# A change to a kernel

A Trainium2 kernel in raw Bass. Each change is traced through the code before it is run; then its result is given, and at the end why.

## The inputs

From the reference program:

~~~python
D_MODEL = 1024
BATCH = 1
SEQ = 256
DEPTH = 1
HEAD_DIM = 64
MIX_WIDTH = D_MODEL
FOX_WIDTH = MIX_WIDTH // 2
SB_WIDTH = MIX_WIDTH - FOX_WIDTH
N_FOX_HEADS = FOX_WIDTH // HEAD_DIM
N_SB_HEADS = SB_WIDTH // HEAD_DIM
IN_PROJ_WIDTH = 3 * FOX_WIDTH + 3 * SB_WIDTH + N_FOX_HEADS
Q_BLOCK = 128
N_MEM = 256
N_XATTN_HEADS = 4
XATTN_HEAD_DIM = D_MODEL // N_XATTN_HEADS
N_GROUPS = 4
EXPERTS_PER_GROUP = 4
N_EXPERTS = N_GROUPS * EXPERTS_PER_GROUP
TOP_K_IN_GROUP = 2
D_FF_EXPERT = D_MODEL // 4
EPS = 1e-6
DEPTH_2 = 2
GRID_W = 64
CTX_LEN = 256
F_GROUPS = 4
F_GROUP_DIM = D_MODEL // 16
F_WIDTH = F_GROUPS * F_GROUP_DIM
M_HEADS = 4
M_HEAD_DIM = 3 * D_MODEL // 32
M_WIDTH = M_HEADS * M_HEAD_DIM
M_CHUNK = 64
K_CONV = 5
A_HEADS = 4
A_NOPE = 64
A_ROPE = 32
A_V = 3 * D_MODEL // 32
A_WIDTH = A_HEADS * A_V
Q_LORA = D_MODEL // 4
KV_LORA = D_MODEL // 8
ROPE_THETA = 10000.0
MLP_HIDDEN = 4 * D_MODEL
MIX_WIDTH_2 = F_WIDTH + M_WIDTH + A_WIDTH
_drawn_inputs = setup_inputs
def setup_inputs(seed=0):
    out = dict(first_inputs(seed))
    for name, value in second_inputs(seed + 1).items():
        if name != "x":
            out[name + "_2"] = value
    return out
def setup_inputs(seed=0):
    import zlib
    import numpy as np
    out = dict(_drawn_inputs(seed))
    spreads = {}
    factors = {'norm_fox_out': 2.827,
     'norm_sb_out': 2.868,
     'norm_xattn': 8.0,
     'norm_mem': 8.0,
     'norm_ffn': 3.016,
     'b_router_group': 64.0,
     'b_router_expert': 6.702,
     'norm_final': 2.692,
     'g_norm1_2': 8.0,
     'g_norm2_2': 4.611,
     'g_mlstm_2': 27.814,
     'g_q_norm_2': 8.0,
     'g_kv_norm_2': 8.0}
    for name, (base, spread) in spreads.items():
        noise = np.random.default_rng([zlib.crc32(name.encode()), seed]).standard_normal(out[name].shape)
        drawn = base * np.exp(spread * noise) if base else spread * noise
        out[name] = __import__('jax').numpy.asarray(drawn.astype(out[name].dtype))
    for name, factor in factors.items():
        out[name] = (out[name] * factor).astype(out[name].dtype)
    return out
~~~

## The kernel

This version passes the check below. Parts that the changes do not touch are left out, as marked.

~~~python
from contextlib import ExitStack
import numpy as np
import concourse.bass as bass
from concourse import mybir
F32 = mybir.dt.float32
F32R = mybir.dt.float32r
ALU = mybir.AluOpType
ACT = mybir.ActivationFunctionType
AX_X = mybir.AxisListType.X
P = 128
D = 1024
KT = D // P
# ... lines 13 to 19 left out
MH = 4
MD = 96
RD = 32
# ... lines 23 to 33 left out
LAYER_PIECES = 1 + N_IN2 + N_OUT2 + N_UPDN
# ... lines 35 to 43 left out
S_L = S_MOE + N_MOE
# ... lines 45 to 51 left out
for _l in range(NL):
# ... lines 53 to 65 left out
for _l in range(NL):
# ... lines 67 to 71 left out
LOOPED = ("n1_1", "fin2")
# ... lines 73 to 80 left out
for _l in range(NL):
# ... lines 82 to 100 left out
OUT_NORMS = [_name for _name, _, _ in NORM_LIST if _name not in V_N and _name not in ("fin1", "ctx")]
def value_count(name, step):
    return V_AT[name] + (_HEAD_STEPS.index(step) if name.startswith("y_") else step) + 1
def normed(name):
    if name == "xattn":
        return JOBS.emptied(JOBS.number("xq", 3))
# ... lines 107 to 133 left out
for _i, (_kind, _n) in enumerate(SEQ + [(None, 0)]):
# ... lines 135 to 166 left out
MOD_LATE = MOD_OUT2 + 6
# ... lines 168 to 174 left out
UNITS = [("fox", h, None) for h in range(NF)] + [("xat", h, None) for h in range(NX)]
for _l in range(NL):
    if _l == 0:
        UNITS += [(f"mctx{_l}", h, None) for h in range(MH)]
    UNITS += [(f"mlat{_l}", h, q) for h in range(MH) for q in range(TB)]
UNIT0 = {}
for _i, _u in enumerate(UNITS):
    UNIT0.setdefault(_u[0], _i)
class Jobs:
    def __init__(self):
        self.first, self.engines, self.counted = {}, [], []
    def add(self, phase, count, engine, counted=True):
        self.first[phase] = len(self.engines)
        self.engines += [engine] * count
        self.counted += [counted] * count
    def number(self, phase, j=0):
        return self.first[phase] + j
    def full(self, n):
# ... lines 193 to 198 stand in the diff
JOBS = Jobs()
for _phase, _count, _engine in [("qk", 8, "act"), ("v", 4, "act"), ("xkv", 8, "act"), ("out1", 4, "dve"),
                                ("xq", 4, "dve"), ("xo", 4, "dve")]:
    JOBS.add(_phase, _count, _engine)
# ... lines 203 to 215 stand in the diff
        def S(name):
            if name not in sems:
                sems[name] = stack.enter_context(nc.semaphore(name))
            return sems[name]
        base = (nc.sbuf_base + 31) // 32 * 32
        top = [0]
        def at(name, shape, off, dtype=F32):
            n = int(np.prod(shape[1:]))
            return nc.alloc_sbuf_tensor_at(name, list(shape), dtype, offset=base + 4 * off)
# ... lines 225 to 232 left out
        uh = at("uh", [P, KT, 2 * T], uh_at, F32R)
# ... lines 234 to 258 left out
        w0 = take(16464)
# ... lines 260 to 281 left out
        hidh = at("hidh", [P, 2, T], w0 + 4608, F32R)
        hidl = at("hidl", [P, 2, T], w0 + 5120, F32R)
        pick = at("pick", [P, TB, 3 * P], w0 + 5632, F32R)
        place = at("place", [P, 3, T], w0 + 6400, F32R)
        count_up = at("count_up", [P, 3 * P], w0 + 7168)
# ... lines 287 to 293 stand in the diff
        hq = at("hq", [P, 4, MD], w0 + 3072)
        hy = at("hy", [P, 4, MD], w0 + 3456)
        qc = at("qc", [P, 6, 512], w0 + 4160)
        qc3 = at("qc3", [MD, 2, 512], w0 + 7232)
        mv = at("mv", [P, 4, MH, MD + 1], w0 + 8256)
        mo = at("mo", [P, 3, 512], w0 + 9808)
# ... lines 300 to 305 left out
        cq = at("cq", [P, 2, 512], w0 + 14416)
        ckv = at("ckv", [P, 512], w0 + 15440)
        kr = at("kr", [MD, 512], w0 + 15952)
# ... lines 309 to 320 left out
        rows = [rows_buf[32 * d:32 * d + MH] for d in range(2)]
        pair = [stack.enter_context(nc.psum_tensor(f"pair{i}", [P, 1024], F32)) for i in range(4)]
        bank = [pair[i // 2][:, 512 * (i % 2):512 * (i % 2) + 512] for i in range(8)]
# ... lines 324 to 341 left out
        def tab(name, rows=P):
            a, n = COL[name]
            return table[0:rows, a:a + n]
# ... lines 345 to 347 left out
        ident, ones = tab("ident"), tab("ones")
        row_ident = [ident[32 * d:32 * d + MH, 32 * d:32 * d + MH] for d in range(2)]
        m_ge = tab("m_ge").rearrange("p (k t) -> p k t", k=2)
        rt_bank = bank[JOBS.number("moe_y", 3) % 4]
        gate_banks = [bank[6], bank[JOBS.number("moe_y", 2) % 4]]
        turn_banks = [bank[JOBS.number("moe_y", j) % 4] for j in range(3)] + [bank[6], bank[7], bank[5], bank[4]]
# ... lines 354 to 356 left out
        slots = route[:, 64:82].rearrange("p (g c) -> p g c", g=3)
# ... lines 358 to 374 left out
        def sm_parts(i):
            kind, _, q = UNITS[i]
# ... lines 377 to 395 left out
        def full(eng, phase, j=0):
            n = JOBS.number(phase, j)
            eng.wait_ge(S("job_full"), JOBS.full(n))
            return bank[n % 4]
        def emptied(ins, engine):
            ins.then_inc(S(f"job_emptied_{engine}"), 1)
        def wait_emptied(eng, phase, j):
            sem, count = JOBS.emptied(JOBS.number(phase, j))
            eng.wait_ge(S(sem), count)
# ... lines 405 to 439 left out
        def _(sp):
# ... lines 441 to 461 left out
            for t, (g, j) in enumerate(MOE_ORDER):
# ... lines 463 to 481 left out
        def _(pool):
# ... lines 483 to 505 left out
            pool.wait_ge(S("job_full"), JOBS.full(JOBS.number("v", 3)))
# ... lines 507 to 509 left out
            pool.wait_ge(S("job_full"), JOBS.full(JOBS.number("xkv", 7)))
# ... lines 511 to 514 left out
            load_w(in_w[1], MOD_IN + 1, MOD_IN)
            sem, count = JOBS.emptied(JOBS.number("moe_y", 3))
            pool.wait_ge(S(sem), count)
            load_c([in_c[:, k, :] for k in range(2)])
            pool.wait_ge(S("conv_sum"), 2)
# ... lines 520 to 525 stand in the diff
                if l == 0 and h == 3:
                    pool.wait_ge(S("ml_e"), 8)
                cols = lin_cols(l)
                pool.dma_start(rb(l, h, k, cols), ml_dram[l, :, h, cols].rearrange("(o d) t -> o d t", o=1)
# ... lines 530 to 535 stand in the diff
                pool.wait_ge(S("rows_out"), 32 * (l + 1))
                pool.wait_ge(S("gcol_full"), 2 * l + 2)
                for k in range(2):
                    row_load(l, 2, k)
                pool.wait_ge(S("job_full"), JOBS.full(JOBS.number(f"va_{l}", 3)))
# ... lines 541 to 547 left out
                sem, count = JOBS.emptied(JOBS.number(f"mo_{l}", 2))
                pool.wait_ge(S(sem), count)
                for t in range(3):
                    to = slice(RD * t, RD * (t + 1))
                    pool.tensor_copy(qc3[to, 0, :], qc[MD:P, t, :]).then_inc(S("qc_moved"), 1)
                    pool.tensor_copy(qc3[to, 1, cols], qc[MD:P, 3 + t, cols]).then_inc(S("qc_moved"), 1)
                    pool.tensor_copy(mo3[to, cols], mo[MD:P, t, cols]).then_inc(S("mo_moved"), 1)
# ... lines 555 to 559 left out
                for j in range(2):
                    pool.wait_ge(S("u_l"), U_AT[f"y_{l}"] + MH + j + 1)
                    for q in range(4):
                        for dst, src in ((uh, yfh), (ul, yfl)):
                            pool.tensor_copy(dst[MD:P, 4 * j + q, cols],
                                             src[32 * q:32 * q + 32, j, cols]).then_inc(S("y_moved"), 1)
                if l + 1 < NL:
                    pool.wait_ge(S("job_full"), JOBS.full(JOBS.number(f"out_{l}", 0)))
# ... lines 568 to 573 left out
        def _(act):
# ... lines 575 to 577 left out
            def hi_part(s, in_count, used):
                act.wait_ge(S(f"piece_in{s}"), in_count)
                act.wait_ge(S("piece_used"), used)
                act.activation(wh[:, s, :], ring[:, s, :], ACT.Copy).then_inc(S("w_hi"), 1)
            def split(to):
                while hi_at[0] <= min(to, hi_end[0] - 1):
# ... lines 584 to 588 left out
                    act.activation(part_of(wh, n), staged(n), ACT.Copy).then_inc(S("w_hi"), 1)
# ... lines 590 to 614 left out
            def round_u(name, i, parts, ready=None):
                sem, count = ready or ("u_v", value_count(name, i))
                act.wait_ge(S(sem), count)
                for hi, v, bias in parts:
                    if bias is None:
                        last = act.activation(hi, v, ACT.Copy)
# ... lines 621 to 623 left out
            def round_tiles(name, cols, steps=8):
                for k in range(steps):
                    j = k + (4 if name == "sb" else 0)
                    round_u(name, k, [(uh[:, j, cols], uv[:, j, cols], None)])
# ... lines 628 to 638 left out
            def transposed(i):
# ... lines 640 to 643 left out
                act.activation(probT[i % 2][:, 0:n], bank[6][:, 0:n], ACT.Copy).then_inc(S("sm_pt"), 1)
# ... lines 645 to 740 left out
            for c in range(8):
                act.wait_ge(S("turned_full"), c + 1)
                act.activation(tok_chunk(uh if c < 4 else ul, c % 4), turn_banks[c][:, :].rearrange("p (a t) -> p a t", a=2),
                               ACT.Copy).then_inc(S("turned"), 1)
# ... lines 745 to 758 left out
            def gathered(f):
                act.wait_ge(S("xg_full"), f + 1)
                act.activation(xgh[:, f, :], bank[6 + f % 2][:, 0:3 * P], ACT.Copy).then_inc(S("xg_hi"), 1)
            def crowd_out(g):
                act.wait_ge(S("crowd_y"), g)
                act.activation(xgh[:, :, crowd(g)], pair[3][:, :].rearrange("p (f t) -> p f t", f=KT),
                               ACT.Copy).then_inc(S("crowd_y_hi"), 1)
            for i, (kind, n) in enumerate(SEQ):
                x, last = eg[:, i % 2, :], FRONT[i][-1]
                if kind == "unit":
# ... lines 769 to 771 left out
                    if i == 0:
                        act.wait_ge(S("gate_full"), 1)
                        for j in range(2):
                            act.activation(gates[:, 2 * j:2 * j + 2, :], gate_banks[j][:, :].rearrange("p (a t) -> p a t", a=2),
                                           ACT.Copy).then_inc(S("gate_set"), 1)
# ... lines 777 to 782 left out
                    act.activation(hidh[:, i % 2, :], x, ACT.Copy).then_inc(S("moe_hi"), 1)
# ... lines 784 to 791 left out
                act.activation(x, bank[4 + i % 2][:, 0:T], ACT.Silu, scale=slots[:, g - 1, 4:5]).then_inc(S("crowd_silu"), 1)
# ... lines 793 to 797 left out
                act.activation(hidh[:, i % 2, :], bank[4 + i % 2][:, 0:T], ACT.Copy).then_inc(S("crowd_hi"), 1)
# ... lines 799 to 801 left out
            def round_ctx(k):
                round_u("c1_0", k, [(uh[:, k, CTX], uv[:, k, CTX], modv[:, 2 * k + 1:2 * k + 2])])
# ... lines 804 to 824 left out
            def round_mod(l, k2):
                first = l * 48 + (0 if k2 == 0 else 24)
                name = f"n{k2 + 1}_{l}"
                for k in range(KT):
                    parts = []
                    for which, cols in ((0, LAT), (1, CTX)):
# ... lines 831 to 833 left out
                        parts.append((uh[:, k, cols], uv[:, k, cols], modv[:, c:c + 1]))
                    round_u(name, k, parts)
            for l in range(NL):
                cols = lin_cols(l)
                n = cols.stop - cols.start
                p0 = S_L + l * LAYER_PIECES + 1
# ... lines 840 to 842 left out
                for j in range(6):
                    split(p0 + j + AHEAD)
                    if l == 0 and j == 1:
                        for t in range(4):
                            square("fin1", t, res[:, 2 * t:2 * t + 2, LAT], P, 512)
                    if l == 0 and j == 5:
                        root("fin1", P, T, D, sq[:, 2, 0:T])
                    if j in (2, 3):
                        log1p_rows(rows[j - 2][:, 1, :], rows[j - 2][:, 2, :], "ml_f", 2 * l + j - 1, "ml_ln")
                    b = full(act, f"mqk_{l}", j)
                    if j >= 3 and l:
                        last = act.activation(qkp[:, j, 1, 2:258], b[:, 0:T], ACT.Copy)
# ... lines 855 to 872 stand in the diff
                    act.activation(qc[:, j, cc], qc[:, j, cc], ACT.Silu).then_inc(S("conv_done"), 1)
                act.preload_act_table_set("natural_log_exp_and_others")
                for j in range(2):
                    split(p0 + 13 + j + AHEAD)
                    b = full(act, f"cq_{l}", j)
                    emptied(act.activation(cq[:, j, cols], b[:, 0:n], ACT.Copy), "act")
                split(p0 + 15 + AHEAD)
                b = full(act, f"ckv_{l}", 0)
                emptied(act.activation(ckv[:, :], b[:, :], ACT.Copy), "act")
                wait_emptied(act, f"ckv_{l}", 0)
                if l == 0:
                    for j in range(2):
                        square("cq_0", j, cq[:, j, :], P, 512)
                else:
                    square("cq_1", 0, cq[:, :, LAT], P, 512)
                for j in range(2):
                    split(p0 + 16 + j + AHEAD)
                    b = full(act, f"pf_{l}", j)
                    if l == 0 and j == 0:
                        act.wait_ge(S("mod_used"), MOD_OUT2)
                    emptied(act.activation(pf[:, j, cols], b[:, 0:n], ACT.Copy), "act")
                for d in range(2):
# ... lines 895 to 897 left out
                    act.activation(gcol[:, d, :, :], bank[4 + d][:, 0:16].rearrange("p (a b) -> p a b", a=4),
                                   ACT.Copy).then_inc(S("gcol_in"), 1)
                def spectrum(s, phase):
                    sc = slice(cols.start + s * T, cols.start + (s + 1) * T)
                    for ft in range(2):
                        b = full(act, f"{phase}{s}_{l}", ft)
                        if phase == "fa":
                            last = act.activation(fa[:, ft, :, :], b[:, :].rearrange("p (a t) -> p a t", a=2), ACT.Copy)
                        else:
                            last = act.activation(yf[:, ft, sc], b[:, 0:T], ACT.Copy)
                        emptied(last, "act")
# ... lines 909 to 918 left out
                for h in range(MH):
                    b = full(act, f"uq_{l}", h)
                    emptied(act.activation(qa[:, h, cols], b[0:MD, 0:n], ACT.Copy, scale=MD ** -0.5), "act")
                for h in range(MH):
                    b = full(act, f"kn_{l}", h)
                    emptied(act.activation(ka[0:64, h, :], b[0:64, :], ACT.Copy), "act")
                for j in range(4):
                    b = full(act, f"va_{l}", j)
                    emptied(act.activation(va[:, j, :], b[:, 0:384], ACT.Copy), "act")
# ... lines 928 to 933 left out
                def round_y(i):
                    if i < MH:
                        round_u(f"y_{l}", i, [(uh[0:MD, i, cols], ya[:, i, cols], None)],
                                ("sm_out", UNIT0[f"mlat{l}"] + TB * (i + 1)))
                    else:
                        j = i - MH
                        round_u(f"y_{l}", i, [(yfh[:, j, cols], yf[:, j, cols], None)],
                                JOBS.emptied(JOBS.number(f"fy1_{l}" if l == 0 else f"fy0_{l}", j)))
                def head_round(h):
                    round_u(f"y_{l}", MH + 2 + h, [(uh[0:MD, MH + h, cols], gate_of(h)[:, cols], None)])
# ... lines 944 to 952 left out
                def head_scale(h):
                    if h:
                        act.wait_ge(S("ml_turned"), l * MH + h)
                    for q in qts:
                        last = act.activation(hy[:, q, :], hq[:, q, :], ACT.Copy, scale=hroot[:, q:q + 1])
                    last.then_inc(S("ml_y"), 1)
                def exps(h, kb):
                    t = 4 * (l * MH + h) + kb
                    for d in range(2):
                        if kb >= 2 or l == 0:
                            act.wait_ge(S("ml_arg"), ml_args(l, h, kb, d))
                        else:
                            act.wait_ge(S(f"rb_in{h}_{kb}"), 16 * (l + 1))
# ... lines 966 to 1044 left out
        def _(pe):
# ... lines 1046 to 1052 left out
            def claim(phase, j=0):
                n = JOBS.number(phase, j)
                if n >= 4:
                    sem, count = JOBS.emptied(n - 4)
                    pe.wait_ge(S(sem), count)
                return bank[n % 4]
# ... lines 1059 to 1070 left out
            def prod_t(o, n, c0, w, xh, xl, start, stop, **flags):
                h, lo = (x[:, n % RING, c0:c0 + w] for x in (wh, wl))
                mm(o, xh, h, start=start, stop=False, **flags)
                mm(o, xh, lo, start=False, stop=False, **flags)
                return mm(o, xl, h, start=False, stop=stop, **flags)
            def finish(ins):
                ins.then_inc(S("job_full"), 1)
# ... lines 1078 to 1080 left out
            def norm(name, p, n):
# ... lines 1082 to 1090 left out
                slots = [3] if name in LOOPED or steps == 1 else [3, (steps - 1) % 2]
# ... lines 1092 to 1416 left out
            def crowd_down(i):
# ... lines 1418 to 1422 left out
                for m in range(2):
                    parts(BACK[i][m])
                    x = slice(m * P, (m + 1) * P)
                    for c in range(2):
                        last = prod_t(bank[6 + c], BACK[i][m], c * 512, 512, hidh[:, i % 2, x], hidl[:, i % 2, x],
# ... lines 1428 to 1466 left out
            for l in range(NL):
                cols = lin_cols(l)
                n = cols.stop - cols.start
                p0 = S_L + l * LAYER_PIECES + 1
                if l:
                    norm(f"n1_{l}", P, 2 * T)
                def tiles_of(phase, j, p, width, cc):
                    b = claim(phase, j)
                    w = cc.stop - cc.start
                    parts(p)
                    for k in range(KT):
                        last = prod(b[0:width, 0:w], p, k, uh[:, k, cc], ul[:, k, cc], k == 0, k == KT - 1, m=width)
                    finish(last)
                if l == 0:
                    outs = [(lambda: bank[4], P, "ml_g_full"), (lambda: claim("mqk_0", 0), P, "job_full"),
                            (lambda: claim("mqk_0", 1), P, "job_full")]
                    parts(p0 - 1)
                    pe.wait_ge(S("w_lo"), p0 + 2)
                    def half(ready, cc, j, k):
                        o, m, _ = outs[j]
                        pe.wait_ge(S("u_l"), U_AT[ready] + k + 1)
                        return prod(o[:, cc], p0 - 1 + j, k, uh[:, k, cc], ul[:, k, cc], k == 0, k == KT - 1, m=m,
# ... lines 1489 to 1498 left out
                    for k in range(KT):
                        for j in range(3):
                            if k == KT - 1 and j:
                                begun.append(p0 - 1 + j)
# ... lines 1503 to 1505 left out
                else:
                    b = [claim(f"mqk_{l}", j) for j in range(2)]
                    together(f"n1_{l}", p0 - 1, [(bank[4][:, :], P, ALL, True, "ml_g_full"),
                                                 (b[0][:, :], P, ALL, True, "job_full"),
                                                 (b[1][:, :], P, ALL, True, "job_full")])
                for j in range(2, 6):
                    if l == 0 and j == 4:
                        norm("fin1", P, T)
                    tiles_of(f"mqk_{l}", j, p0 + j, P, ALL if j < 3 else cols)
                banks = [claim(f"mv_{l}", j) for j in range(4)]
                for s in range(4):
                    parts(p0 + 6 + s)
# ... lines 1518 to 1539 stand in the diff
                        for k, r in enumerate((0, 4)):
                            last = mm(bank[4 + d][:, 16 * k + kb * MH:16 * k + (kb + 1) * MH],
                                      rows[d][:, r, kb * P:(kb + 1) * P], row_ident[d], start=True, stop=True)
                    last.then_inc(S("gcol_full"), 1)
                cn = tab("cn").rearrange("p (b n) -> p b n", b=2)
                sn = tab("sn").rearrange("p (b n) -> p b n", b=2)
                def spectrum(s, phase):
                    c0 = cols.start + s * T
                    for ft in range(2):
                        b = claim(f"{phase}{s}_{l}", ft)
                        wait_emptied(pe, f"pf_{l}" if phase == "fa" else f"fa{s}_{l}", ft)
# ... lines 1551 to 1557 left out
                        finish(last)
# ... lines 1559 to 1574 left out
                for h in range(MH):
                    b = claim(f"uq_{l}", h)
                    for k in range(2):
                        last = mm(b[0:MD, 0:n], uq[:, k, h * MD:(h + 1) * MD], cq[:, k, cols],
                                  start=(k == 0), stop=(k == 1))
                    finish(last)
                for h in range(MH + 1):
                    b = claim(f"rot_{l}", h)
# ... lines 1583 to 1588 stand in the diff
                for h in range(MH):
                    b = claim(f"kn_{l}", h)
                    finish(mm(b[0:64, :], ukv[:, h * 64:(h + 1) * 64], ckv[:, :], start=True, stop=True))
                for j in range(4):
                    b = claim(f"va_{l}", j)
                    finish(mm(b[:, 0:384], ckv[:, j * P:(j + 1) * P], ukv[:, 256:640], start=True, stop=True))
# ... lines 1595 to 1617 left out
                def values(h, kb):
                    kk = 4 * (l * MH + h) + kb
                    pe.wait_ge(S("ml_p"), kk + 1)
                    for d in range(2):
                        b = bank[mlb(l, 2 * (h % 2) + d)]
                        for q in ml_tiles(l, kb, d):
                            opens = kb == 0 and q == ml_tiles(l, 0, d)[0]
                            last = mm(b[:, q * (MD + 1):(q + 1) * (MD + 1)], sq[:, 2 * (kb % 2) + d, q * P:(q + 1) * P],
                                      mv[:, kb, h, :], start=opens, stop=(kb == 3),
                                      skip_group_check=True)
                    last.then_inc(S("ml_v"), 1)
                def head_turn(h):
# ... lines 1630 to 1632 left out
                    for q in range(cols.start // P, 4):
                        last = pe.transpose(bank[6 + h % 2][0:MD, q * P:(q + 1) * P], hy[:, q, :], ident)
                    last.then_inc(S("ml_turned"), 1)
                for j in range(4):
                    claim(f"mlstm_{l}", j)
                keys(0, 0)
                for t, (h, kb) in enumerate(ML_STEPS):
# ... lines 1640 to 1645 left out
                    values(h, kb)
                s = p0 + N_IN2
                def output(b, m, k):
                    if m < 2:
                        pe.wait_ge(S("u_l"), U_AT[f"y_{l}"] + (k + 1 if k < MH else k + 3))
                    return prod(b[:, 0:n], s + m, k, uh[:, k, cols], ul[:, k, cols], k == 0, k == KT - 1)
                pe.wait_ge(S("ml_sum"), l * MH + MH - 1)
                pe.wait_ge(S("y_moved"), 16 * (l + 1))
                early = [bank[JOBS.number(f"out_{l}", m) % 4] for m in range(2)]
# ... lines 1655 to 1662 left out
                for m in range(2):
                    if m:
                        begun.append(s + m)
                    finish(output(early[m], m, KT - 1))
                for m in range(2, KT):
                    b = claim(f"out_{l}", m)
# ... lines 1669 to 1671 left out
                    finish(last)
                norm(f"n2_{l}", P, n)
                for half, name in enumerate("ab"):
                    pu = p0 + N_IN2 + N_OUT2 + half * 32
                    b0 = JOBS.number(f"up{name}_{l}")
                    e_dve, e_act = JOBS.emptied(b0 - 1)[1], JOBS.emptied(b0)[1]
                    if half == 0:
                        together(f"n2_{l}", pu, [(claim(f"upa_{l}", j)[:, 0:n], P, cols, True, "job_full")
                                                 for j in range(3)])
                        b = claim(f"upa_{l}", 3)
                        parts(pu + 3)
                        for k in range(KT):
                            last = prod(b[:, 0:n], pu + 3, k, uh[:, k, cols], ul[:, k, cols], k == 0, k == KT - 1)
# ... lines 1685 to 1713 left out
        def _(dve):
            ch = Chain(dve, "dve_step")
            tt, ts, stt = dve.tensor_tensor, dve.tensor_scalar, dve.scalar_tensor_tensor
# ... lines 1717 to 1845 left out
            ts(crow[:, 0, :], bank[6][0:NF, 0:T], tab("b_forget", NF), None, ALU.add).then_inc(S("fox_f"), 1)
# ... lines 1847 to 1858 left out
            dve.tensor_copy(ident_r[:, :], ident).then_inc(S("fox_c"), 1)
# ... lines 1860 to 1909 left out
            def add_to_res(phase, name, first, mods, gain, hi, lo, v):
                for s in range(4):
# ... lines 1912 to 1917 left out
                    dve.wait_ge(S("job_emptied_dve"), JOBS.emptied(JOBS.number(phase, s))[1])
                    for k in (2 * s, 2 * s + 1):
                        ts(v[:, k, :], res[:, k, LAT], tab(gain)[:, k:k + 1], None, ALU.mult).then_inc(S("u_v"), 1)
# ... lines 1921 to 1956 left out
            ts(hidl[:, 1, 0:P], ones, 0.0, None, ALU.mult).then_inc(S("moe_zero"), 1)
            ts(eps2, tab("eps"), EPS, None, ALU.mult).then_inc(S("eps2_set"), 1)
# ... lines 1959 to 1968 left out
            ts(logit_rows[0:20, :], logit_rows[0:20, :], tab("b_route", 20), None, ALU.add).then_inc(S("rt_rows"), 1)
# ... lines 1970 to 1991 left out
            ts(nbest, best, -1.0, None, ALU.mult).then_inc(S("rt_max"), 1)
# ... lines 1993 to 2060 left out
            for i, (kind, n) in enumerate(SEQ):
                x, last, b = eg[:, i % 2, :], FRONT[i][-1], bank[4 + i % 2]
                if kind == "unit":
# ... lines 2064 to 2080 left out
                    if i == 1:
                        dve.wait_ge(S("slots_full"), 1)
                        for g in range(3):
                            ts(place[:, g, :], slot_of, route[:, 1 + g:2 + g], None, ALU.is_equal)
                        dve.tensor_copy(slots[:, :, 0:5], slot_sums.rearrange("p (g c) -> p g c", g=3)[:, :, 0:5]).then_inc(
# ... lines 2086 to 2094 left out
                stt(x, b[:, T:2 * T], slots[:, g - 1, n % EG:n % EG + 1], x, ALU.mult, ALU.mult).then_inc(S("crowd_v"), 1)
# ... lines 2096 to 2109 left out
            def ctx_rest(k):
                rest("c1_0", k, [(ul[:, k, CTX], uv[:, k, CTX], uh[:, k, CTX], modv[:, 2 * k + 1:2 * k + 2])])
# ... lines 2112 to 2118 left out
            for s in range(4):
                dve.wait_ge(S("moe_down"), s + 1)
                b = bank[JOBS.number("moe_y", s) % 4]
                r = res[:, 2 * s:2 * s + 2, LAT]
                emptied(tt(r, b[:, :].rearrange("p (a t) -> p a t", a=2), r, ALU.add), "dve")
# ... lines 2124 to 2135 left out
            def mod_bias(l, first=0, last=N_MOD, gains=range(2)):
                m = slice(2 * (N_MOD * l + first), 2 * (N_MOD * l + last))
                ch.link(tt(modv[:, m], modv[:, m], tab("b_mod")[:, m], ALU.add))
                for k2 in gains:
                    c = 2 * (l * 48 + 8 + 24 * k2)
                    ch.link(stt(gmod[:, 2 * l + k2, :], modv[:, c:c + 16], 1.0, tab(f"g{k2 + 1}_{l}"),
                                ALU.add, ALU.mult))
            def norm_mod(l, k2):
# ... lines 2144 to 2147 left out
                for k in range(KT):
                    vals, lows = [], []
                    for which, cols in ((0, LAT), (1, CTX)):
# ... lines 2151 to 2158 left out
                        lows.append((ul[:, k, cols], uv[:, k, cols], uh[:, k, cols], modv[:, c:c + 1]))
                    steps.append((vals, lows))
                norm(f"n{k2 + 1}_{l}", steps)
            for l in range(NL):
                cols = lin_cols(l)
                n = cols.stop - cols.start
                p0 = S_L + l * LAYER_PIECES + 1
                norm_mod(l, 0)
                split(p0 + 3)
                bg = tab(f"b_g_{l}")
                def gate_bias(d):
                    dve.wait_ge(S("ml_g_full"), l + 1)
                    ri, rf = slice(32 * d, 32 * d + MH), slice(64 + 32 * d, 64 + 32 * d + MH)
                    ts(rows[d][:, 0, :], bank[4][ri, :], bg[ri, :], None, ALU.add)
                    ts(rows[d][:, 1, :], bank[4][rf, :], bg[rf, :], None, ALU.add).then_inc(S("ml_f"), 1)
                dve.memset(qkp[:, :, :, 0:2], 0.0)
                dve.memset(mv[:, :, :, MD:MD + 1], 1.0)
                dve.memset(kr[0:64, :], 0.0)
                ch.link(dve.memset(qkp[:, :, :, 258:260], 0.0))
                def gate_rows(d):
                    rr = rows[d]
                    dve.wait_ge(S("ml_ln"), 2 * l + d + 1)
                    ch.link(stt(rr[:, 1, :], rr[:, 1, :], 0.0, rr[:, 2, :], ALU.min, ALU.subtract))
# ... lines 2182 to 2195 left out
                    ts(rr[:, 3, :], rr[:, 3, :], -1.0, None, ALU.mult).then_inc(S("ml_rows"), 1)
                taps = tab(f"conv_{l}").rearrange("p (h t) -> p h t", h=8)
                def conv(j):
# ... lines 2199 to 2202 left out
                    ch.link(ts(o, qkp[:, j, segs, 0:T], taps[:, j, 0:1], None, ALU.mult))
# ... lines 2204 to 2208 left out
                for j in range(16):
                    split(p0 + j + AHEAD)
# ... lines 2211 to 2230 left out
                split(p0 + 17 + AHEAD)
                g = tab(f"g_qn_{l}")
                dve.wait_ge(S("norm_rstd"), NORM[f"cq_{l}"] + 1)
                for j in range(2):
                    last = stt(cq[:, j, cols], cq[:, j, cols], g[:, j:j + 1], rstd[:, 0:n], ALU.mult, ALU.mult)
# ... lines 2236 to 2238 left out
                for h in range(MH + 1):
                    b = full(dve, f"rot_{l}", h)
                    o = qa[:, h, LAT] if h < MH else kr[:, LAT]
# ... lines 2242 to 2244 left out
                    emptied(tt(o, o, t1, ALU.add), "dve")
                dve.wait_ge(S("job_emptied_dve"), JOBS.emptied(JOBS.number(f"rot_{l}", MH))[1])
                for h in range(MH):
                    last = dve.tensor_copy(ka[64:96, h, :], kr[64:96, :])
# ... lines 2249 to 2257 left out
                def rest_y(i):
                    if i < MH:
                        rest(f"y_{l}", i, [(ul[0:MD, i, cols], ya[:, i, cols], uh[0:MD, i, cols], None)])
# ... lines 2261 to 2265 left out
                def args(h, kb):
# ... lines 2267 to 2269 left out
                    dve.wait_ge(S(f"rb_in{h}_{kb % 2}"), 16 * (l + 1))
# ... lines 2271 to 2357 left out
                for half, name in enumerate("ab"):
# ... lines 2359 to 2363 left out
                    def late_one(i, j):
                        if half == 0:
                            t, turn, g = j + j // 2, 6, MOD_LATE + j + j // 2
                        else:
                            t, turn, g = j, 4, g0 + j
                        dve.wait_ge(S(f"mod_in{t % 2}"), i * (8 * turn) + 16 * (g // 2 + 1))
# ... lines 2370 to 2420 left out
                    b0, f0 = JOBS.number(f"dn{name}_{l}"), JOBS.full(JOBS.number(f"dn{name}_{l}"))
# ... lines 2422 to 2459 left out
                    elif nxt:
# ... lines 2461 to 2467 left out
                        for j in range(2):
                            dve.wait_ge(S("job_full"), f0 + 6 + j)
                            emptied(gated(0, 6 + j, bank[(b0 + j) % 4], 5), "dve")
# ... lines 2471 to 2482 left out
def pack(inputs):
# ... lines 2484 to 2491 left out
    def moving(w, c0, c1, k, width):
        out = []
        for c in range(c0, c1, width):
            for g in range(KT // k):
                t = np.zeros((P, PIECE), np.float32)
                part = w[g * k * P:(g + 1) * k * P, c:c + width].reshape(k, P, width).transpose(1, 0, 2)
                t[:, 0:k * width] = part.reshape(P, k * width)
                out.append(t)
        return out
    def placed(groups):
        t = np.zeros((P, KT, P), np.float32)
        for c, w in groups:
            t[:, :, c:c + w.shape[1]] = w.reshape(KT, P, -1).transpose(1, 0, 2)
        return [t.reshape(P, PIECE)]
    w = f["w_in"][0]
    slots = fm(w, 0, 1024) + fm(w, 1536, 2560) + placed([(0, w[:, 3072:])]) + moving(w, 1024, 1536, 4, T) + moving(w, 2560, 3072, 4, T)
    slots += fm(f["w_xkv"][0], 0, 1024) + moving(f["w_xkv"][0], 1024, 2048, 4, T)
    slots += fm(f["w_out"][0], 0, 1024) + fm(f["w_xq"][0], 0, 1024) + fm(f["w_xo"][0], 0, 1024)
    slots += placed([(0, f["w_router_group"][0]), (4, f["w_router_expert"][0])])
    downs = [[f["w_exp_down"][0, e][m * P:(m + 1) * P, :] for m in range(2)] for e in range(NE)]
    for g in range(NG):
        for what, n in unit_pieces():
            e, m = EG * g + n // 2, n % 2
# ... lines 2515 to 2526 stand in the diff
        for k in range(KT):
            r0 = (640 if k < MH else 256) + MD * (k % MH)
            t[0:MD, :, k, :] = wo[r0:r0 + MD].reshape(MD, KT, P)
            t[MD:, :, k, :] = wo[32 * k:32 * k + 32].reshape(32, KT, P)
        slots += [t[:, m].reshape(P, PIECE) for m in range(KT)]
        wd = f["w_down_2"][l].reshape(2, 2, 8, P, KT, P).transpose(0, 4, 1, 3, 2, 5).reshape(2, 16, P, PIECE)
        for half in range(2):
            slots += fm(f["w_up_2"][l], half * FF // 2, (half + 1) * FF // 2) + list(wd[half])
    assert len(slots) == N_PIECES
    for e in range(NE):
        both = np.concatenate([f["w_exp_gate"][0, e], f["w_exp_up"][0, e]], 1).reshape(4, 2, P, 512)
        slots += list(both.transpose(0, 2, 1, 3).reshape(4, P, PIECE)) + downs[e]
    stream = np.stack(slots)
    assert stream.shape == (N_PIECES + N_MOE, P, PIECE), stream.shape
    table = np.zeros((P, N_COLS), np.float32)
    def put(name, a, rows=P):
        c, n = COL[name]
        table[0:rows, c:c + n] = a.reshape(rows, n)
# ... lines 2545 to 2549 left out
    put("ident", np.eye(P, dtype=np.float32))
# ... lines 2551 to 2554 left out
    put("m_ge", np.concatenate([np.full((P, 2, 1), BIG), np.where(t >= key, 0.0, BIG)], 2))
# ... lines 2556 to 2558 left out
    put("cdsd", np.concatenate([cd, sd], 1) / 128.0)
# ... lines 2560 to 2562 left out
    nf = RD // 4
    freqs = (np.float32(10000.0) ** (-np.arange(nf, dtype=np.float32) / np.float32(nf))).astype(np.float32)
    ang = np.zeros((RD, T), np.float32)
# ... lines 2566 to 2580 left out
    put("eps", np.full((P, 1), EPS))
    put("tiny", np.full((P, 1), 1e-37))
# ... lines 2583 to 2589 left out
    put("b_route", np.concatenate([f["b_router_group"][0], f["b_router_expert"][0]]), 20)
    put("c16", np.concatenate([f["c_2"].reshape(8, P), f["c_ctx_2"].reshape(8, P)], 0), 16)
# ... lines 2592 to 2595 left out
    for l in range(NL):
        for k2 in (1, 2):
            g = cols_of(f[f"g_norm{k2}_2"][l])
            put(f"g{k2}_{l}", np.stack([g, g], 2))
# ... lines 2600 to 2603 left out
        for t in range(6):
            c = (384 if t < 3 else 0) + np.concatenate([MD * (t % 3) + np.arange(MD), 3 * MD + RD * (t % 3) + np.arange(RD)])
            taps[:, t, :] = f["conv_qk_2"][l][:, c].T
        put(f"conv_{l}", taps)
        bg = np.zeros((P, 1), np.float32)
        for i, row in enumerate((0, 64, 32, 96)):
            bg[row:row + MH, 0] = f["b_gates_2"][l][4 * i:4 * i + MH]
        put(f"b_g_{l}", bg)
# ... lines 2612 to 2631 left out
~~~

## The check

Each version is built for the chip and then run in the instruction-level simulator with its race detector on. The run must end, and the outputs must be finite and agree with the reference within bounds. A version can fail by a data race, a semaphore race, a deadlock, NaN or inf, wrong values, a read of memory that it has not written, or a refusal by the build. The simulator fills memory that was never written with NaN and refuses most reads of bytes that still belong to an earlier tile.

## Change 1, to the kernel above

~~~diff
--- before.py
+++ after.py
@@ -193,6 +193,8 @@
         return self.counted[: n + 1].count(True)
     def emptied(self, n):
         engine = self.engines[n]
+        if engine == "none":
+            return self.emptied(n - 4)
         if engine.startswith("mlstm"):
             return "ml_sum", MH * (int(engine[-1]) + 1)
         return f"job_emptied_{engine}", self.engines[: n + 1].count(engine)
@@ -203,13 +205,13 @@
 JOBS.add("moe_y", 4, "dve", False)
 for _l in range(NL):
     _w = 2 if _l == 0 else 1
-    for _phase, _count, _engine in [("mqk", 6, "act"), ("mv", 4, "act"), ("mo", 3, "act"), ("krt", 1, "act"), ("cq", 2, "act"),
+    for _phase, _count, _engine in [("mqk", 6, "act"), ("mv", 4, "act"), ("mo", 3, "act"), ("turn", 1, "none"), ("cq", 2, "act"),
                                     ("ckv", 1, "act"), ("pf", 2, "act"),
                                     ("fa0", 2, "act"), ("fy0", 2, "act"), ("fa1", 2 * (_w - 1), "act"), ("fy1", 2 * (_w - 1), "act"),
                                     ("uq", 4, "act"), ("rot", 5, "dve"), ("kn", 4, "act"), ("va", 4, "act"),
                                     ("mlstm", 4, f"mlstm{_l}"),
                                     ("out", 8, "dve"), ("upa", MC, "act"), ("dna", 8, "dve"), ("upb", MC, "act"), ("dnb", 8, "dve")]:
-        JOBS.add(f"{_phase}_{_l}", _count, _engine, _phase != "mlstm")
+        JOBS.add(f"{_phase}_{_l}", _count, _engine, _phase not in ("mlstm", "turn"))
 def build(nc, w_stream, mod_stream, c_rows, ml_dram, table_in, small_in, x_in, mem_in, ctx_in, out):
     with ExitStack() as stack:
         sems = {}
@@ -287,7 +289,7 @@
         route = at("route", [P, 96], w0 + 7552)
         first_i = at("first_i", [P, 8], w0 + 7648, mybir.dt.int32)
         qkp = at("qkp", [P, 6, TB, 260], w0)
-        kr_t = at("kr_t", [P, 4, RD], w0 + 3120)
+        kr_in = at("kr_in", [P, 512], w0 + 3120)
         qa = at("qa", [MD, MH, 512], w0)
         ka = at("ka", [MD, MH, 512], w0 + 2048)
         ml = at("ml", [P, 6, 512], w0)
@@ -520,6 +522,12 @@
             load_w(in_w[0], MOD_IN, MOD_IN)
             for g in range(MOD_IN + 2, MOD_OUT2):
                 load_w(in_w[g % 2], g, MOD_IN)
+            def turned_keys(l):
+                pool.wait_ge(S("kr_out"), l + 1)
+                for q in range(4):
+                    pool.dma_start(kr[64 + 8 * q:72 + 8 * q, :],
+                                   kr_in[32 * q + 4:32 * q + 12, :]).then_inc(S("kr_moved"), 16)
+            turned_keys(0)
             pool.wait_ge(S("mod_used"), MOD_OUT2)
             pool.dma_start(lw[:, :], small_in[0]).then_inc(S("lw_in0"), 16)
             def row_load(l, h, k):
@@ -530,6 +538,8 @@
                                .to_broadcast([P, 2, cols.stop - cols.start])).then_inc(S(f"rb_in{h}_{k}"), 16)
             for l in range(NL):
                 cols = lin_cols(l)
+                if l:
+                    turned_keys(l)
                 for d in range(2):
                     pool.wait_ge(S("ml_rows"), 2 * l + d + 1)
                     pool.dma_start(ml_dram[l, d], rows[d][:, 3, :]).then_inc(S("rows_out"), 16)
@@ -855,18 +865,18 @@
                     else:
                         last = act.activation(qkp[:, j, :, 2:258], b[:, :].rearrange("p (s t) -> p s t", s=2), ACT.Copy)
                     emptied(last, "act")
+                    if j == 1:
+                        act.wait_ge(S("ml_g_full"), l + 1)
+                        act.activation(kr_in[:, :], bank[4][:, :], ACT.Copy).then_inc(S("kr_out"), 1)
                 split(p0 + 9 + AHEAD)
                 for j in range(4):
                     b = full(act, f"mv_{l}", j)
-                    act.activation(kr_t[:, j, :], b[:, 384:384 + RD], ACT.Copy)
                     emptied(act.activation(mv[:, j, :, 0:MD], b[:, 0:384].rearrange("p (h d) -> p h d", h=MH), ACT.Copy),
                             "act")
                 for j in range(3):
                     split(p0 + 10 + j + AHEAD)
                     b = full(act, f"mo_{l}", j)
                     emptied(act.activation(mo[:, j, cols], b[:, 0:n], ACT.Sigmoid), "act")
-                b = full(act, f"krt_{l}", 0)
-                emptied(act.activation(kr[64:64 + RD, :], b[0:RD, :], ACT.Copy), "act")
                 for j in range(6):
                     cc = ALL if j < 3 else cols
                     act.wait_ge(S("conv_sum"), 6 * l + j + 1)
@@ -1518,22 +1528,18 @@
                     for tb in range(4):
                         for k in range(2):
                             t = slice(tb * P, (tb + 1) * P)
-                            last = prod_t(banks[tb][:, 0:416], p0 + 6 + s, k * 416, 416, uh[:, 2 * s + k, t],
+                            last = prod_t(banks[tb][:, 0:384], p0 + 6 + s, k * 384, 384, uh[:, 2 * s + k, t],
                                           ul[:, 2 * s + k, t], s + k == 0, s == 3 and k == 1)
                         if s == 3:
                             finish(last)
                 for j in range(3):
                     tiles_of(f"mo_{l}", j, p0 + 10 + j, P, cols)
-                b = claim(f"krt_{l}")
-                wait_emptied(pe, f"mv_{l}", 3)
-                for tb in range(4):
-                    last = pe.transpose(b[0:RD, tb * P:(tb + 1) * P], kr_t[:, tb, :], ident)
-                finish(last)
                 for j in range(2):
                     tiles_of(f"cq_{l}", j, p0 + 13 + j, P, cols)
                 tiles_of(f"ckv_{l}", 0, p0 + 15, P, ALL)
                 for j in range(2):
                     tiles_of(f"pf_{l}", j, p0 + 16 + j, P, cols)
+                pe.wait_ge(S("kr_out"), l + 1)
                 for d in range(2):
                     pe.wait_ge(S("ml_rows"), 2 * l + d + 1)
                     for kb in range(4):
@@ -1583,6 +1589,8 @@
                     if h < MH:
                         wait_emptied(pe, f"uq_{l}", h)
                     src = qa[:, h, LAT] if h < MH else kr[:, LAT]
+                    if h == MH:
+                        pe.wait_ge(S("kr_moved"), 64 * (l + 1))
                     finish(mm(b[0:MD, 0:T], tab("rot", MD), src, start=True, stop=True))
                 pe.wait_ge(S("norm_out"), normed(f"ckv_{l}")[1])
                 ukv = ltab("ukv")
@@ -2515,12 +2523,12 @@
             slots += [downs[e][m]] if what == "down" else fm(f[f"w_exp_{what}"][0, e], m * P, (m + 1) * P)
     for l in range(NL):
         w = f["w_in_2"][l]
-        slots += placed([(c, w[:, 1792 + 4 * i:1796 + 4 * i]) for i, c in enumerate((0, 64, 32, 96))])
+        slots += placed([(c, w[:, 1792 + 4 * i:1796 + 4 * i]) for i, c in enumerate((0, 64, 32, 96))] +
+                        [(32 * i + 4, w[:, 2192 + 8 * i:2200 + 8 * i]) for i in range(4)])
         def by_heads(c):
             return [placed([(0, w[:, c + MD * t:c + MD * (t + 1)]),
                             (MD, w[:, c + 3 * MD + RD * t:c + 3 * MD + RD * (t + 1)])])[0] for t in range(3)]
-        values = np.concatenate([w[:, 1024:1408], w[:, 2192:2224]], 1)
-        slots += by_heads(640) + by_heads(256) + moving(values, 0, 416, 2, 416) + by_heads(1408)
+        slots += by_heads(640) + by_heads(256) + moving(w, 1024, 1408, 2, 384) + by_heads(1408)
         slots += fm(w, 1808, 2064) + fm(w, 2064, 2192) + fm(w, 0, 256)
         wo = f["w_out_2"][l]
         t = np.zeros((P, KT, KT, P), np.float32)
~~~

### Trace

1. The hunks, in order.
 - `emptied`: an engine `"none"` defers to job n-4.
 - Job table: `krt` (act) becomes `turn` (none, uncounted).
 - SBUF: `kr_t` (128 floats at w0+3120) becomes `kr_in` [P, 512] at w0+3120, ending at w0+3632.
 - Pool: `turned_keys(l)` issues four DMAs from `kr_in` to `kr[64:96]`. It waits on `kr_out` and increments `kr_moved` by 16 each. It is called before the `mod_used` wait for l=0 and at the loop head for l=1.
 - ACT: at j==1 it copies bank 4 to `kr_in` and increments `kr_out`. The `kr_t` and `kr` copies go.
 - PE: value width 416 becomes 384, and the transpose job with `wait_emptied(mv,3)` goes. A `kr_out` wait precedes the gcol matmuls, and a `kr_moved` wait of 64*(l+1) precedes the last rot.
 - pack: key columns move into the gate piece, and the value pieces narrow.

2. Job arithmetic. Within a layer the offsets are mqk 0-5, mv 6-9, mo 10-12, turn 13, cq 14-15, ckv 16, pf 17-18. Claims: cq_0 needs 10, cq_1 needs 11, ckv needs 12, and pf_0 needs 13. Job 13 is "none", so it resolves to 9, which is mv_3. That was the last real tenant of the bank, and ACT empties it after its copy. pf_1 needs 14. `engines[:n+1].count("act")` omits turn, and ACT has one increment fewer. `full` counts only True entries, and PE has one `finish` fewer. Numbers modulo 4 do not shift, so every later bank is unchanged. The counts agree.

3. Does the packed piece carry the right columns? Gates lie at 0-3, 64-67, 32-35 and 96-99. Keys for i=0..3 lie at 4-11, 36-43, 68-75 and 100-107, from columns 2192-2199 up to 2216-2223. Nothing overlaps. The DMA for q=0 takes rows 4:12 to kr rows 64:72; q=3 takes 100:108 to 88:96. The 32 key rows arrive in order. The remaining columns of the piece are zero, and the output uses m=P, so the whole bank is written before ACT reads it. For l=0 the halves use `o[:, cc]`; for l=1 the output is `bank[4][:, :]` over ALL. Both give 512 columns.

4. Value width. `moving(w, 1024, 1408, 2, 384)` gives one c and four groups, so four pieces as before, with 2*384=768 columns of 1024. PE reads `k * 384, 384`, that is 0:384 and 384:768. ACT reads `b[:, 0:384]`. This matches, and the piece count is kept.

5. Could bank 4 be overwritten before ACT has copied it? The visible next writers are the gcol matmuls, `bank[4 + d]`, now behind `pe.wait_ge(S("kr_out"), l + 1)`. In layer 0, `norm("fin1", P, T)` comes between, and its bank is in left-out lines. Layer 1's gate matmul follows the layer 0 wait in PE order.

6. Could ACT and DVE read bank 4 together? DVE's `gate_bias` waits for `ml_g_full` >= l+1 and reads rows 0, 32, 64 and 96 onward. ACT waits on the same value and reads all partitions. The printed lines show no order between the two reads. The Trainium skill's PSUM page states that two engines on one bank and quadrant at once collide, reads against reads included. On silicon this is a real exposure if they overlap. ACT reaches the copy only after mqk_0 and mqk_1 are drained, while the `gate_bias` calls stand in left-out lines. As memory contents no value changes, since both only read. Whether the race detector counts two reads as a conflict is not shown. This remains open.

7. Space for `kr_in`. `qkp` is 6*2*260=3120 floats, ending exactly at w0+3120, so the live conv input is untouched. `qc` starts at w0+4160. `ka` covers w0+2048 to 4096, `hq` 3072 to 3456 and `hy` 3456 to 3840, so all three alias `kr_in`. ACT writes `ka[0:64]` only after `full(act, kn)`. PE issues kn after the rot loop, whose last trip waits for `kr_moved`, so the DMAs have read `kr_in` in full. DVE's `ka[64:96]` copy waits for rot MH to be emptied, again after `kr_moved`. hq and hy come later still. Other tenants of 3248-3632 have unseen addresses.

8. Is the first write of `kr_in` safe against older tenants? In layer 0 it needs `ml_g_full`, whose matmuls consume n1_0, which is computed after the `moe_y` results are added to res. In layer 1 it needs n1_1, after the layer 0 down projections. Compute readers of the older data are ordered by these chains. A concurrent mod load could only be judged from the missing addresses.

9. Reads and writes of `kr`. DVE sets `kr[0:64]` to zero; the DMA writes 64:96, disjoint partitions. PE reads `kr[:, LAT]` after 64 (l=0) or 128 (l=1). DVE rotates `kr` after `full(dve, rot, MH)`, which is downstream of that wait. The `ka` copy takes all 512 columns, and the DMA delivered 512. For l=1 the DMA overwrites kr only after `kr_out`=2, and that depends through the norm on layer 0's finished DVE work. No stale read appears.

10. Semaphores. Four DMAs share `kr_moved`, but the waited value is the full sum 64, so partial counts from different DMAs cannot satisfy it early. The l=1 DMAs are issued after `kr_out`=2, which follows PE's wait for 64. `kr_out` has one incrementer, ACT.

11. Does Pool block anything? For l=0, `turned_keys(0)` follows `conv_sum` >= 2 and the mod loads through MOD_OUT2-1. ACT's pf_0 already waits for `mod_used` MOD_OUT2, so those loads must progress before pf, without help from rot. ACT's `kr_out` at j==1 needs PE's gate, mqk_0 and mqk_1 groups; Pool then issues the DMAs and reaches the lw load. For l=1, Pool waits for `kr_out`=2 before the rows of layer 1; ACT reaches it from `ml_g_full`=2. PE's gcol wait on `kr_out` needs no later PE work. No cycle is visible.

12. Removed waits. PE's `wait_emptied(mv, 3)` guarded the transpose source, which is gone; pf_0's claim reinstates the same count. The old ACT write to `kr` and its reader order are replaced by `kr_moved`.

13. Legality. ACT copies fp32 PSUM to SBUF on 128 partitions. Pool's DMAs are SBUF to SBUF, so start partitions 4, 36, 68 and 100 fall under no compute quadrant rule. Each has dim 0 stepping one row and contiguous 512-float rows.

14. Weighing. No certain fault was met. The riskiest new access is ACT's read of bank 4 beside DVE's gate reads, with the wider `kr_in` second. PE's `kr_out` wait closes the visible overwrite, and PE's `kr_moved` wait closes the aliasing with `ka`. The forecast is a pass, with a bank conflict or a hidden alias as the main remaining danger.

Verdict before the run: it passes the check (chance of passing: 75 in 100).

### Result

The version failed with a data race.

~~~text
PsumBankConflict: PSUM bank conflict (core 0): DVE READ(pair2) and the earlier Activation READ(pair2) both use PSUM bank 4, partitions 0-31, and nothing orders them: the earlier instruction is Activation instruction #855 and engine DVE is only synchronized with Activation instructions through #851.
Prior Instruction I-3277 : ACT Activation wait:S[ml_g_full]>=2 out=[dt.float32@kr_in_105_set:[[512, 128], [1, 512]]] in=[dt.float32@pair2_set:[[1024, 128], [1, 512]], 0, 1, 0] func=ActivationFunctionType.Copy  update:S[kr_out]++1
Current Instruction I-13642 : DVE TensorScalarPtr wait:S[ml_g_full]>=2 out=[dt.float32@rows_buf_56_set:[[2560, 4], [1, 512]]] in=[dt.float32@pair2_set:[[1024, 4], [1, 512]], dt.float32@table_49_set+3973:[[3974, 4], [1, 1]]] op0=AluOpType.add reverse0=False op1=AluOpType.bypass reverse1=False apply_transpose=False is_tensor_scalar_addr=False is_scalar_tensor_tensor=False is_tensor_tensor_scan=False negate_second_output=False 
~~~

## Trying a fix

Step 6 found it: I-3277 is ACT's `kr_in` copy and I-13642 DVE's `gate_bias` read, both released by `ml_g_full` >= 2 in layer 1, on bank 4, partitions 0-31. The copy must follow both `gate_bias` calls; `ml_f` >= 2*l+2 supplies that.

~~~diff
--- before.py
+++ after.py
@@ -866,6 +866,6 @@
                         last = act.activation(qkp[:, j, :, 2:258], b[:, :].rearrange("p (s t) -> p s t", s=2), ACT.Copy)
                     emptied(last, "act")
-                    if j == 1:
-                        act.wait_ge(S("ml_g_full"), l + 1)
+                    if j == 3:
+                        act.wait_ge(S("ml_f"), 2 * l + 2)
                         act.activation(kr_in[:, :], bank[4][:, :], ACT.Copy).then_inc(S("kr_out"), 1)
                 split(p0 + 9 + AHEAD)
~~~

Each `gate_bias` ends with one `ml_f` increment, so 2*l+2 follows all four DVE reads and, through them, the gate matmuls. At j==3 `log1p_rows` already receives that count, so no new cycle should arise. PE still holds the gcol writes behind `kr_out`. Bank 4 stays occupied longer, so a hidden writer, or an unseen tenant of `kr_in`, is the remaining risk. A pass is likely. Chance of passing: 79 in 100.

The patched version passed the check.

The run confirms that a copy held behind both `gate_bias` calls passes the check; the patched version was not run on a chip. The patch cures the fault and keeps the change, but `kr_out`, and the key DMAs that wait for it, come later in the order. "The copy must follow" is too strong: either order would end the conflict. `gate_bias` might wait for `kr_out` instead, if the copy went back to its `ml_g_full` wait and stood ahead of the `fin1` squares; beside the patched `ml_f` wait it would deadlock. The move to `j == 3` and the new wait were not tested apart. That each layer calls `gate_bias` exactly twice, and that nothing else raises `ml_f`, rests on left-out lines.

## Why change 1 failed

The deciding rule, in the message and in the Trainium skill's PSUM page, is that two engines must be ordered on one bank and quadrant, reads included. By that page, overlapping ScalarE and VectorE reads raise `PSUM_COLLISION` and mostly return wrong data, so on a chip the results could be wrong whenever the two overlap. Before the change, DVE was the only printed reader of the gate results in that bank.

The trace in hindsight. Step 6 found the pair and the rule, then left it open: "Whether the race detector counts two reads as a conflict is not shown." The check's list does not name a PSUM bank conflict, but step 6 itself cites the rule "reads against reads included", and the detector reported the pair. The other doubt, that the `gate_bias` calls stand in left-out lines, did not excuse it: the printed wait of both reads is `ml_g_full`, and no printed line orders either read after the other.

"As memory contents no value changes" holds for the bank alone: on the chip colliding reads mostly return wrong data, so `kr_in` and `rows` could receive wrong values. Step 14 then said "No certain fault was met" and named this very access as the riskiest, yet forecast a pass; the PE `kr_out` wait that it cites orders the later matmuls and not DVE's read.

The counts in steps 2, 3, 4 and 7 hold on recount. Step 11's layer 0 Pool order rests partly on lines left out.

To carry over. When a change adds a reader of a PSUM bank on a second engine, list every access to that bank and quadrant by another engine, reads and writes alike, and look for waits, direct or through a third engine, that put each before or after the new read. A shared wait on the producer's semaphore releases both engines and by itself does not order them against each other, and two unordered reads of one bank and quadrant count as a conflict.
